# A change to a kernel

A Trainium2 kernel in raw Bass. Each change is traced through the code before it is run; then its result is given, and at the end why.

## The inputs

From the reference program:

~~~python
D_MODEL = 1024
BATCH = 1
SEQ = 512
DEPTH = 1
DEC_BATCH = 8
DEC_SEQ = 8
PAST_LEN = 4096
PAGE_SIZE = 128
EPS = 1e-6
D_FF = ((8 * D_MODEL // 3 + 127) // 128) * 128
GLA_WIDTH = D_MODEL // 2
GLA_HEADS = 4
GLA_DV = GLA_WIDTH // GLA_HEADS
GLA_DK = GLA_DV // 2
GLA_QK_WIDTH = GLA_HEADS * GLA_DK
GLA_GATE_RANK = 16
GLA_TAU = 16.0
GLA_CHUNK = 16
S5_WIDTH = D_MODEL - GLA_WIDTH
S5_P = 16
S5_GROUPS = S5_WIDTH // S5_P
S5_N = 64
S5_DT_MIN = 0.001
S5_DT_MAX = 0.1
MIX_WIDTH = GLA_WIDTH + S5_WIDTH
CROSS_HEADS = 4
CROSS_DH = D_MODEL // CROSS_HEADS
MEM_LEN = 256
IN_SIZES = (GLA_QK_WIDTH, GLA_QK_WIDTH, GLA_WIDTH, GLA_GATE_RANK, GLA_WIDTH, S5_WIDTH)
IN_WIDTH = sum(IN_SIZES)
SPLIT_POINTS = tuple(int(s) for s in np.cumsum(IN_SIZES)[:-1])
kernel_name = "hymba_gla_s5_macaron_decode_step"
~~~

The reference program's inputs, by name, type and shape:

~~~text
x_prompt: float32 [1, 512, 1024]
x_sample: float32 [8, 8, 1024]
state_gla: float32 [1, 8, 4, 64, 128]
state_s5_re: float32 [1, 8, 32, 64]
state_s5_im: float32 [1, 8, 32, 64]
cache_mem_k: float32 [1, 8, 256, 4, 256]
cache_mem_v: float32 [1, 8, 256, 4, 256]
mem_prompt: float32 [1, 256, 1024]
g_ffn1: float32 [1, 1024]
w_ffn1_gu: float32 [1, 1024, 5632]
w_ffn1_down: float32 [1, 2816, 1024]
g_mix: float32 [1, 1024]
w_in: float32 [1, 1024, 2064]
w_gla_gate: float32 [1, 16, 256]
b_gla_gate: float32 [1, 256]
g_gla_out: float32 [1, 128]
s5_lambda_re: float32 [1, 32, 64]
s5_lambda_im: float32 [1, 32, 64]
s5_log_dt: float32 [1, 32]
s5_b_re: float32 [1, 32, 64, 16]
s5_b_im: float32 [1, 32, 64, 16]
s5_c_re: float32 [1, 32, 16, 64]
s5_c_im: float32 [1, 32, 16, 64]
s5_d: float32 [1, 32, 16]
s5_w_glu: float32 [1, 32, 16, 16]
s5_b_glu: float32 [1, 32, 16]
w_out: float32 [1, 1024, 1024]
g_cross: float32 [1, 1024]
g_mem: float32 [1, 1024]
w_cq: float32 [1, 1024, 1024]
w_ckv: float32 [1, 1024, 2048]
w_co: float32 [1, 1024, 1024]
g_ffn2: float32 [1, 1024]
w_ffn2_gu: float32 [1, 1024, 5632]
w_ffn2_down: float32 [1, 2816, 1024]
g_final: float32 [1024]
~~~

## The kernel

This version passes the check below. Parts that the changes do not touch are left out, as marked.

~~~python
import math
from contextlib import ExitStack
import concourse.bass as bass
from concourse import mybir
F32 = mybir.dt.float32
F32R = mybir.dt.float32r
I32 = mybir.dt.int32
ALU = mybir.AluOpType
ACT = mybir.ActivationFunctionType
AX = mybir.AxisListType.X
P = 128
D = 1024
KD = D // P
TP, NB, BT = 512, 8, 8
TS = NB * BT
T = TP + TS
TH = T // 2
NT = (T + P - 1) // P
# ... lines 19 to 32 left out
CD = 256
# ... lines 34 to 38 left out
MW = 10752
C_ID, C_SCAN, C_MASK, C_CHUNK, C_BATCH = 0, P, P + T, P + T + 7 * CH, P + T + 7 * CH + C5P
C_END = C_BATCH + NB
G_FFN1, G_MIX, G_CROSS, G_FFN2, G_FINAL, G_MEM = range(6)
def hymba_kernel(nc, A, O, consts):
    with ExitStack() as ctx:
# ... lines 45 to 50 left out
        def S(name):
            if name not in sems:
                sems[name] = ctx.enter_context(nc.semaphore(name))
            return sems[name]
        cst = sb("cst", [P, C_END])
        ident = cst[:, C_ID:C_ID + P]
# ... lines 57 to 60 left out
        mean_d, mean_dv = sb("mean_d", [P, P]), sb("mean_dv", [P, P])
        gains = sb("gains", [P, 6, KD])
        eps = sb("eps", [P, 1])
# ... lines 64 to 66 left out
        xh = sb("xh", [P, KD, T], F32R)
        xl = sb("xl", [P, KD, T], F32R)
# ... lines 69 to 74 left out
        acc = sb("acc", [P, NT * P])
        sq = sb("sq", [P, 2, T])
        R = sb("R", [P, T])
        gua = sb("gua", [P, 3, T])
        gs, us, act = (gua[:, i, :] for i in range(3))
        mst = sb("mst", [P, 6])
        AR = sb("AR", [P, 16 * T + MW])
        PR = AR[:, 0:16 * T].rearrange("p (f t) -> p f t", t=T)
        MM = AR[:, 16 * T:16 * T + MW]
        def view(base, at, *dims):
            n = 1
            for d in dims:
                n *= d
            v = base[:, at:at + n]
            if len(dims) == 1:
                return v
            names = "abcd"[:len(dims)]
            return v.rearrange(f"p ({' '.join(names)}) -> p {' '.join(names)}",
                               **{k: d for k, d in zip(names[1:], dims[1:])})
        PS = ctx.enter_context(nc.psum_tensor("PS", [P, 8, 512], F32))
        def bank(b, *dims, at=0, rows=P):
            n = 1
            for d in dims:
                n *= d
            v = PS[0:rows, :, :].rearrange("p b n -> p (b n)")[:, b * 512 + at:b * 512 + at + n]
            if len(dims) == 1:
                return v
            names = "abcd"[:len(dims)]
            return v.rearrange(f"p ({' '.join(names)}) -> p {' '.join(names)}",
                               **{k: d for k, d in zip(names[1:], dims[1:])})
# ... lines 105 to 160 left out
        SCp = view(MM, 9600, H, 4, CH)
        SCs = view(Xs, 8192, H, CH)
        oroot = (ge[0][:, 1, :], gk[0][:, 1, :], gq[0][:, 1, :], sq[:, 0, :])
        osq = (gs, ge[0][:, 0, :], gk[0][:, 0, :], gq[0][:, 0, :])
        KVT = view(MM, 0, 16, M)
        KVN = view(MM, 4096, 2, 2 * D)
        mh = yh[:, :, 0:M]
        ml = yl[:, :, 0:M]
        mnat = view(MM, 4096, 2, D)
        msq = view(MM, 6144, D)
        qT = PR[:, 0:8, :]
        PT = view(AR, 8 * T, H, 2, TP)
        KB = [view(Xs, 4096, 2, D), view(Xs, 6144, 2, D), view(MM, 0, 2, D), view(MM, 2048, 2, D)]
        KBT = view(MM, 8192, KD, M)
        pp = view(Xs, 0, H, M)
        att = view(Xs, 1024, 16)
        os = view(Xs, 1040, 2, M)
# ... lines 178 to 184 stand in the diff
            n0 = sum(g["n"] for g in groups)
            groups.append(dict(kind=kind, src=src, n=nblk, K=K, row0=row0, cols=cols, n0=n0, **kw))
        def ffn(which):
            f0 = 0
            for i, nf in enumerate(FGROUPS):
                add("gu", A[f"w_ffn{which}_gu"], 2 * nf, KD, 0, (f0 * P, F + f0 * P, P), f0=f0 + (which - 1) * FT)
                add("down", A[f"w_ffn{which}_down"], KD, nf, f0 * P, (0, P, 2 * P),
                    norm=(1 if which == 1 else 4) if i == 2 else None, half=True)
                f0 += nf
        ffn(1)
        add("proj", A["w_in"], 8, KD, 0, (0, P, 2 * P), f0=0, first=True)
        add("proj", A["w_in"], 8, KD, 0, (D + RANK, D + RANK + P, 2 * P), f0=8)
        add("down", A["w_out"], KD, KD, 0, (0, P, 2 * P), norm=2, half=False)
        add("kv", A["w_ckv"], 16, KD, 0, (0, P, 2 * P))
        add("q", A["w_cq"], KD, KD, 0, (0, P, 2 * P))
        add("down", A["w_co"], KD, KD, 0, (0, P, 2 * P), norm=3, half=False)
        ffn(2)
        W_IN, W_OUT, KV, W_Q, W_O, FFN2 = 6, 8, 9, 10, 11, 12
        gain_of = {0: G_FFN1, 1: G_MIX, 2: G_CROSS, 3: G_FFN2, 4: G_FINAL}
# ... lines 204 to 209 left out
        ps_free = S("ps_free")
        sq_ready, acc_ready = S("sq_ready"), S("acc_ready")
        x_hi, x_lo = S("x_hi"), S("x_lo")
        acc_zero = S("acc_zero")
        ss, rt, r_ready = S("ss"), S("rt"), S("r_ready")
# ... lines 215 to 221 stand in the diff
                self.eng, self.n = eng, {}
            def __call__(self, ins, name, by=1):
                ins.then_inc(S(name), by)
                self.n[name] = self.n.get(name, 0) + by
                self.eng.wait_ge(S(name), self.n[name])
        def chunk(t, k):
            return t[:, bass.ds(k, 1), :].rearrange("p a t -> p (a t)")
        @block.sync
        def _(e):
# ... lines 231 to 233 left out
            for g in groups:
                K, (c0, c1, step) = g["K"], g["cols"]
                src = g["src"][0, g["row0"]:g["row0"] + K * P, :].rearrange("(k p) n -> p k n", p=P)
                def load(i):
                    for par in range(2):
                        e.wait_ge(w_lo, i * 2 + (g["n0"] + par + 1))
                        e.dma_start(raw[:, par, 0:K * P].rearrange("p (k n) -> p k n", k=K),
                                    src[:, :, bass.ds(i * step + (c0, c1)[par], P)]).then_inc(raw_in[par], 16)
                first = 0
                if g is groups[0]:
                    first = 1
                    load(0)
                    e.wait_ge(S("x_tr"), KD)
                    with nc.allow_non_contiguous_dma(reason="16-column rows of w_in, small parameters"):
                        e.dma_start(wzg, A["w_in"][0, :, D:D + RANK].rearrange("(k p) r -> p k r", p=P)).then_inc(S("wzg_in"), 16)
# ... lines 249 to 255 left out
                        for a, nm in enumerate(("s5_b_re", "s5_b_im")):
# ... lines 257 to 262 left out
                        for a, nm in enumerate(("state_s5_re", "state_s5_im")):
# ... lines 264 to 267 left out
                if g is groups[W_O]:
                    first = 1
                    load(0)
                    for n in range(2 * NB):
                        if n < 2:
                            e.wait_ge(mm_done, groups[W_O]["n0"] + 2)
# ... lines 274 to 276 left out
                            e.wait_ge(S("kbt_mm"), 2 * (n - 4) + 2)
                        else:
                            e.wait_ge(S("pvs_mm"), n - 4 - NB + 1)
                        kv_src = A["cache_mem_k" if n < NB else "cache_mem_v"][0, n % NB]
# ... lines 281 to 286 stand in the diff
            e.memset(mean_dv[:], 1.0 / DV).then_inc(s_const, 1)
            e.memset(eps[:], EPS).then_inc(s_const, 1)
            e.memset(one[:], 1.0).then_inc(s_const, 1)
            e.memset(acc[:, T:], 0.0).then_inc(s_const, 1)
            def sums(m):
                if m:
                    e.wait_ge(ss, m)
                    e.wait_ge(acc_ready, 8 * m)
                e.memset(acc[:, 0:T], 0.0).then_inc(acc_zero, 1)
                e.wait_ge(acc_zero, m + 1)
                for k in range(KD):
                    e.wait_ge(sq_ready, 8 * m + k + 1)
                    if 8 * m + k:
                        e.wait_ge(acc_ready, 8 * m + k)
                    e.tensor_tensor(acc[:, 0:T], acc[:, 0:T], sq[:, k % 2, :], ALU.add).then_inc(acc_ready, 1)
            mark = Mark(e)
            TTT, TSC = e.tensor_tensor, e.tensor_scalar
# ... lines 304 to 307 left out
            def poly(o, x, coeffs):
                own(TSC(o, x, coeffs[0], coeffs[1], ALU.mult, ALU.add))
                for c in coeffs[2:]:
                    mul(o, o, x)
                    own(TSC(o, o, c, None, ALU.add))
            def exp(o, x, k, pw):
                own(TSC(x, x, 88.0, -87.0, ALU.min, ALU.max))
                own(TSC(k, x, 1.4426950408889634, ROUND, ALU.mult, ALU.add))
                own(TSC(k, k, -ROUND, None, ALU.add))
# ... lines 317 to 429 left out
            e.wait_ge(mm_done, groups[W_IN]["n0"] + 2)
            e.memset(TT, 0.0).then_inc(S("tt_zero"), 1)
            e.wait_ge(mm_done, groups[W_OUT]["n0"] + 2)
# ... lines 433 to 435 left out
            e.wait_ge(ps_free, groups[W_OUT]["n0"] + 2)
# ... lines 437 to 445 left out
            for lv, hs in enumerate(LEVELS):
                TL, b = T if hs <= 4 else TP, (lv + 1) % 2
                e.wait_ge(S("e_ok"), lv + 1)
                if lv >= 1:
                    e.wait_ge(S("lev_mm"), lv)
                    e.wait_ge(S("ktok_mm"), NT)
                mark(TTT(gk[b][:, :, 0:TL], PR[:, 2:4, 0:TL], ge[b][:, :, 0:TL], ALU.mult), "lev_k")
                if lv == 0:
                    e.wait_ge(S("vtok_mm"), NT)
                    mark(e.memset(vtok[TS:P, NT - 1, :], 0.0), "v_zero")
# ... lines 456 to 458 left out
            e.wait_ge(mm_done, groups[W_O]["n0"] + 2)
            mark(e.memset(qz, 0.0), "qz_own")
            e.wait_ge(ps_free, groups[W_O]["n0"] + 2)
# ... lines 462 to 467 left out
            sums(3)
            sums(4)
        @block.tensor
        def _(e):
# ... lines 472 to 478 stand in the diff
                for i in range(K):
                    k = (first_k + i) % K
                    if ready:
                        e.wait_ge(ready[0], ready[1] + i + 1)
                    for wi, (w, x) in enumerate(((wh, xa), (wh, xb), (wl, xa))):
                        for j in range(parts):
# ... lines 485 to 499 stand in the diff
                        dense(i * 2 + (g["n0"] + par), par, g["K"], xa, xb, **kw)
            def mean_squares(src, mean, b):
                mm(bank(b, 512), mean[:], src[:, 0:512])
                return mm(bank(b + 1, T - 512), mean[:], src[:, 512:T])
            def rms(m):
                e.wait_ge(acc_ready, 8 * (m + 1))
                mean_squares(acc, mean_d, 4).then_inc(ss, 1)
# ... lines 507 to 509 left out
            for k in range(KD):
                if k >= 2:
                    e.wait_ge(x_ev, k - 1)
                for j in range(NT):
                    w = min(P, T - j * P)
                    last = e.transpose(bank(4 + 2 * (k % 2), w, at=j * P), xin[0:w, j, k * P:(k + 1) * P],
                                       ident[0:w, 0:w])
                last.then_inc(S("x_tr"), 1)
            def s5_turn():
                e.wait_ge(S("d_s5"), 16 * 12)
                e.transpose(bank(4, G), nat2[0:G, 0, :], ident[0:G, 0:G])
                e.transpose(bank(4, G, at=G), nat2[0:G, 1, :], ident[0:G, 0:G]).then_inc(S("lam_mm"), 1)
                for j in range(4):
                    last = e.transpose(bank(5, P, at=j * P), nat[:, j, :], ident)
                last.then_inc(S("c_mm"), 1)
                e.wait_ge(S("x0n_in"), 64)
                for j in range(2):
                    e.transpose(bank(6, P, at=j * P), x0n[:, j, :], ident)
                    last = e.transpose(bank(6, P, at=256 + j * P), x0sn[:, j, :], ident)
                last.then_inc(S("x0_mm"), 1)
            def s5_matrices():
                e.wait_ge(S("wt_ok"), 1)
                for r in range(8):
                    if r >= 2:
                        e.wait_ge(S("win_ok"), r - 1)
                    for j in range(4):
                        last = e.transpose(bank(4 + r % 2, P, at=j * P), WT[:, 4 * r + j, :, :].rearrange("p s q -> p (s q)"), ident)
                    last.then_inc(S("win_mm"), 1)
                e.wait_ge(S("ca_ok"), 1)
                for r in range(8):
                    if r >= 2:
                        e.wait_ge(S("kt_ok"), r - 1)
                    for j in range(4):
                        g = 4 * r + j
                        last = mm(bank(6 + r % 2, P, at=j * P, rows=P5), Bb[:, g, :],
                                  CA[:, g, 0:L5, :].rearrange("p j q -> p (j q)"))
                    last.then_inc(S("kt_mm"), 1)
                e.wait_ge(S("win_ok"), 8)
                e.wait_ge(S("kt_ok"), 8)
            def ffn_pe(first, m):
# ... lines 550 to 556 stand in the diff
                        s5_turn()
                    dense_group(first + 2 * i + 1, yh, yl, ready=(hid_lo, done))
# ... lines 559 to 565 stand in the diff
                for j in range(2):
                    last = mm(bank(6 + j, TH, rows=RANK), wzg[:, k, :], h[:, k, j * TH:(j + 1) * TH],
                              start=k == 0, stop=k == KD - 1)
            last.then_inc(S("zg_mm"), 1)
            e.wait_ge(ps_free, groups[W_OUT]["n0"] + 2)
            for s in range(L5):
                if s >= 2:
                    e.wait_ge(S("ut_ok"), s - 1)
                for j in range(4):
                    last = e.transpose(bank(s % 2, P, at=j * P, rows=C5), PR[:, 12 + j, s::L5], ident)
                last.then_inc(S("ut_mm"), 1)
            e.wait_ge(S("ut_ok"), L5)
            for r in range(5):
                if r >= 2:
                    e.wait_ge(S("u2_ok"), r - 1)
                for j in range(7 * r, min(G, 7 * r + 7)):
                    last = e.transpose(bank(2 + r % 2, C5, at=(j % 7) * C5),
                                       UT[:, j, :, :].rearrange("p s q -> p (s q)"), ident[0:C5, 0:C5])
# ... lines 584 to 588 left out
            for i in range(2):
                for j in range(2):
                    last = mm(bank(2 * i + j, TH), wgate[0:RANK, i * P:(i + 1) * P], zg[0:RANK, j * TH:(j + 1) * TH])
            last.then_inc(S("z_mm"), 1)
            for r in range(5):
                if r >= 2:
                    e.wait_ge(S("d_ok"), r - 1)
                for j in range(7 * r, min(G, 7 * r + 7)):
                    at = (j % 7) * C5
# ... lines 598 to 621 left out
            e.transpose(bank(2, P, at=2 * P, rows=G), sm[:, 14, :], ident).then_inc(S("s1_mm"), 1)
# ... lines 623 to 645 left out
            for r in range(len(LEVELS) + 1):
# ... lines 647 to 663 left out
                if r == 0:
                    e.wait_ge(S("ke_ok"), 1)
                    e.wait_ge(S("vtok_ok"), NT)
# ... lines 667 to 673 left out
                    e.wait_ge(S("ktok_ok"), NT)
# ... lines 675 to 696 left out
            for f in range(2):
                for hh in range(2):
                    hd, a = 2 * f + hh, hh * DK
                    B = 4 * f + 2 * hh
                    for c in range(1, NCH):
                        mm(bank(B, CH, at=c * CH), Sall[a:a + DK, f, c, :], gq[1][a:a + DK, f, c * CH:(c + 1) * CH],
                           start=(c == 1), stop=False, skip_group_check=True)
                    for b in range(NB):
                        t0 = TP + b * BT
                        mm(bank(B, BT, at=t0), S0[a:a + DK, f, b, :], gq[1][a:a + DK, f, t0:t0 + BT],
                           start=(b == 0), stop=False, skip_group_check=True)
                    for j in range(NT):
                        w = min(P, T - j * P)
                        last = mm(bank(B, w, at=j * P), vtok[:, j, hd * DV:(hd + 1) * DV], SC[:, hd, j, 0:w],
# ... lines 711 to 717 left out
            dense_group(W_OUT, yh, yl, ready=(S("mix_ok"), 0), first_k=4)
            e.wait_ge(S("mem_ok"), 2)
            e.wait_ge(mm_done, groups[KV]["n0"] + 2)
            for k in range(KD):
                if k >= 2:
                    e.wait_ge(S("memx_lo"), k - 1)
                for j in range(2):
                    last = e.transpose(bank(4 + k % 2, P, at=j * P), mnat[:, j, k * P:(k + 1) * P], ident)
                last.then_inc(S("memt_mm"), 1)
            dense_group(KV, yh, yl, ready=(S("memx_lo"), 0), width=M, parts=1)
            e.wait_ge(ps_free, groups[W_Q]["n0"] + 2)
            for r in range(8):
                if r >= 2:
                    e.wait_ge(S("nat_ok"), r - 1)
                for j in range(4):
# ... lines 733 to 739 stand in the diff
                    for f in range(2):
                        last = mm(bank(4 * (1 - j % 2), M, at=hd * M), qT[:, 2 * hd + f, j * P:(j + 1) * P],
                                  KVT[:, 2 * hd + f, :], start=f == 0, stop=f == 1)
                last.then_inc(S("s_mm"), 1)
            prompt_scores(0)
            for j in range(4):
# ... lines 746 to 752 left out
                for hd in range(H):
                    for f in range(2):
                        last = e.transpose(bank(6, P, at=(2 * hd + f) * P), pp[:, hd, f * P:(f + 1) * P], ident)
                last.then_inc(S("pt_mm"), 1)
            e.wait_ge(S("pt_ok"), 4)
            for f in range(8):
                if f >= 2:
                    e.wait_ge(S("pv_lo"), f - 1)
                for j in range(2):
                    last = mm(bank(4 + f % 2, TP), KVN[:, j, D + f * P:D + (f + 1) * P], PT[:, f // 2, j, :],
# ... lines 763 to 781 left out
            for b in range(NB):
                for half in range(2):
                    e.wait_ge(S(("kbt_a", "kbt_v")[half]), b + 1)
                    for hd in (2 * half, 2 * half + 1):
                        for f in range(2):
                            last = mm(PS[32 * hd:32 * hd + 32, 6 + b // 4, 0:M], qz[:, 2 * hd + f, b, :],
# ... lines 788 to 796 left out
            for c in range(2):
# ... lines 798 to 800 left out
                for b in range(4 * c, 4 * c + 4):
                    e.wait_ge(S(f"kb_in{b % 4}"), 16 * (b // 4 + 3))
                    for hd in range(H):
                        for j in range(2):
                            last = mm(PS[32 * hd:32 * hd + 32, c, 0:CD], PTz[:, j, hd, b, :],
# ... lines 806 to 808 left out
            for c in range(2):
                e.wait_ge(S("os_ok"), c + 1)
                for f in range(2):
                    last = e.transpose(bank(2 + c, P, at=f * P), os[:, c, f * P:(f + 1) * P], ident)
                last.then_inc(S("ost_mm"), 1)
# ... lines 814 to 828 stand in the diff
            def conv(gi, i, par):
                n0, K = groups[gi]["n0"], groups[gi]["K"]
                e.wait_ge(raw_in[par], i * 16 + (n0 // 2 * 16 + 16))
                e.wait_ge(mm_done, i * 2 + (n0 + par + 1))
                e.activation(wh[:, par, 0:K * P], raw[:, par, 0:K * P], ACT.Copy).then_inc(w_hi, 1)
            def group(gi, body, hook=None):
                g = groups[gi]
                def step(i, last, hook=None):
# ... lines 837 to 847 stand in the diff
                with e.Fori(1 if hook else 0, g["n"] // 2 - 1) as i:
                    step(i, False)
                step(g["n"] // 2 - 1, True)
            def norm_in(m, i, par):
                e.wait_ge(acc_ready, i * 2 + (8 * m + par - 1))
                k = i * 2 + par
                if m < 4:
# ... lines 855 to 863 stand in the diff
                    def hidden(i, n, par, g=g):
                        if par == 0:
                            e.wait_ge(g_scaled, i + (g["f0"] + 1))
                            e.activation(act[:], gs[:], ACT.Silu).then_inc(g_act, 1)
                        else:
                            e.wait_ge(hid, i + (g["f0"] + 1))
                            e.activation(chunk(yh, i), us[:], ACT.Copy).then_inc(hid_hi, 1)
                    def down(i, n, par, d=d):
                        if d["norm"] is not None:
                            e.wait_ge(ps_free, n + 3)
                            norm_in(d["norm"], i, par)
                    group(gi + 2 * i, hidden, hook=(lambda: rms(m)) if i == 0 else None)
                    group(gi + 2 * i + 1, down)
            def nothing(i, n, par):
                pass
            with nc.allow_non_contiguous_dma(reason="gains, 4 KB each"):
                for i, name in enumerate(("g_ffn1", "g_mix", "g_cross", "g_ffn2", "g_final", "g_mem")):
                    g = A[name] if name == "g_final" else A[name][0]
                    e.dma_start(gains[:, i, :], g.rearrange("(k p) -> p k", p=P)).then_inc(s_load, 16)
# ... lines 883 to 885 left out
            for k in range(KD):
                e.wait_ge(x_ev, k + 1)
                e.activation(xh[:, k, :], h[:, k, :], ACT.Copy, scale=gains[:, G_FFN1, k:k + 1]).then_inc(x_hi, 1)
                if k >= 2:
                    e.wait_ge(acc_ready, k - 1)
                e.activation(sq[:, k % 2, :], h[:, k, :], ACT.Square).then_inc(sq_ready, 1)
            ffn(0, 0)
            for r in range(8):
                e.wait_ge(S("win_mm"), r + 1)
                e.activation(Win[:, 4 * r:4 * r + 4, :], bank(4 + r % 2, 4, P), ACT.Copy).then_inc(S("win_ok"), 1)
# ... lines 896 to 901 left out
            with nc.allow_non_contiguous_dma(reason="16 columns a row"):
                e.wait_ge(S("tt_zero"), 2)
                for gi in range(8):
                    e.dma_start(wglu[16 * gi:16 * gi + 16, :, 16 * gi:16 * gi + 16],
                                A["s5_w_glu"][0].rearrange("(j g) p q -> g p j q", j=4)[gi]).then_inc(S("glu_in"), 16)
            for s in range(L5):
                e.wait_ge(S("ut_mm"), s + 1)
                e.activation(UT[:, :, s, :], bank(s % 2, G, P5, rows=C5), ACT.Copy).then_inc(S("ut_ok"), 1)
# ... lines 910 to 913 left out
            for half in range(2):
                gg = slice(16 * half, 16 * half + 16)
                e.wait_ge(S("scan_ok"), 1)
                e.activation(zin[0:64, gg, :], zz[64:128, gg, :], ACT.Copy).then_inc(S("swap_a"), 1)
            e.wait_ge(S("s1_ok"), 1)
            e.wait_ge(S("swap_a"), 2)
            for r in range(8):
                e.wait_ge(S("y_mm"), r + 1)
                for t in range(2):
                    e.activation(Y2[:, 4 * t:4 * t + 4, 64 * r:64 * r + 64].rearrange("p t (g q) -> p g t q", g=4),
                                 bank(r, 4, L5, P5, rows=C5)[:, :, 4 * t:4 * t + 4, :], ACT.Gelu_apprx_tanh).then_inc(S("y_g"), 1)
            for f in range(4):
# ... lines 926 to 928 left out
                e.activation(sig.rearrange("p (a t) -> p a t", a=2), PS[:, 2 * (f % 2):2 * (f % 2) + 2, 0:TH], ACT.Sigmoid,
                             bias=bglu[:, f:f + 1]).then_inc(S("sig_ok"), 1)
                e.wait_ge(S("so_ok"), f + 1)
                e.activation(yh[:, 4 + f, :], og, ACT.Copy).then_inc(S("mix_hi"), 1)
            e.wait_ge(S("s1o_ok"), 1)
            for a, nm in enumerate(("re", "im")):
# ... lines 935 to 937 left out
                e.dma_start(O[f"s5_{nm}_p"][0, 0], s1o[0:G, 2, 64 * a:64 * a + 64]).then_inc(s5_out, 16)
# ... lines 939 to 941 left out
            for j in range(NT):
                w = min(P, T - j * P)
                e.wait_ge(S("vtok_mm"), j + 1)
                e.activation(vtok[0:w, j, :], bank(6 + j % 2, 512, rows=w), ACT.Copy).then_inc(S("vtok_ok"), 1)
            e.wait_ge(S("ke_rel"), 2)
            e.activation(ge[0], ge[0], ACT.Exp, scale=1.0 / TAU).then_inc(S("ke_exp"), 1)
            for j in range(NT):
                w = min(P, T - j * P)
                e.wait_ge(S("ktok_mm"), j + 1)
                e.activation(ktok[0:w, j, :], bank(6 + j % 2, 2 * P, rows=w), ACT.Copy).then_inc(S("ktok_ok"), 1)
            for lv, hs in enumerate(LEVELS):
# ... lines 953 to 956 left out
                e.activation(d, d, ACT.Exp, scale=-1.0 / TAU).then_inc(S("e_ok"), 1)
            e.wait_ge(S("lev_q"), len(LEVELS) - 1)
            e.wait_ge(S("lev_k"), len(LEVELS) - 1)
            e.activation(ge[1], zb, ACT.Exp, scale=1.0 / TAU).then_inc(S("eb_ok"), 1)
# ... lines 961 to 967 left out
            for hd in range(H):
                e.activation(oroot[hd], oroot[hd], ACT.Exp, scale=-0.5).then_inc(S("ort"), 1)
            for hd in range(H):
                e.activation(PR[:, 8 + hd, :], PR[:, 8 + hd, :], ACT.Silu).then_inc(S("rs_ok"), 1)
            for hd in range(H):
                e.wait_ge(S("og_ok"), hd + 1)
                e.activation(yh[:, hd, :], us[:] if hd % 2 else act[:], ACT.Copy).then_inc(S("mix_hi"), 1)
            e.wait_ge(S("st_ok"), 1)
            e.wait_ge(S("snew_ok"), 1)
            for f in range(2):
                e.dma_start(O["gla_p"][0, 0, 2 * f:2 * f + 2].rearrange("q d e -> (q d) e"), Sall[:, f, NCH, :]).then_inc(gla_out, 16)
                e.dma_start(O["gla_s"][0, :, 2 * f:2 * f + 2].rearrange("b q d e -> (q d) b e"), Snew[:, f, :, :]).then_inc(gla_out, 16)
# ... lines 980 to 982 left out
            def norm2(i, n, par):
                e.wait_ge(ps_free, n + 3)
                norm_in(2, i, par)
            def memory_squares():
# ... lines 987 to 989 left out
                e.activation(mst[:, 2:4], mst[:, 0:2], ACT.Sqrt, bias=eps[:], scale=1.0 / D).then_inc(S("mrt"), 1)
            group(W_OUT, norm2, hook=memory_squares)
            e.wait_ge(mm_done, groups[KV]["n0"] + 2)
            for k in range(KD):
                e.wait_ge(S("memt_mm"), k + 1)
                e.activation(mh[:, k, :], bank(4 + k % 2, M), ACT.Copy, scale=gains[:, G_MEM, k:k + 1]).then_inc(S("memx_hi"), 1)
            group(KV, nothing)
            e.wait_ge(S("nat_ok"), 8)
            for j in range(2):
                for a, nm in enumerate(("mem_k", "mem_v")):
                    e.dma_start(O[nm][0, 0, j * P:(j + 1) * P].rearrange("m h d -> m (h d)"),
                                KVN[:, j, a * D:(a + 1) * D]).then_inc(kv_out, 16)
            group(W_Q, nothing, hook=lambda: rms(2))
            def softmax(r, w):
# ... lines 1004 to 1006 left out
                for hd in range(H):
                    e.activation(pp[0:w, hd, :], bank(4 * (1 - r % 2), H, M, rows=w)[:, hd, :], ACT.Exp, bias=att[0:w, 4 + hd:5 + hd],
                                 scale=CD ** -0.5, accum_out=att[0:w, 8 + hd:9 + hd]).then_inc(S("exp_ok"), 1)
            def softmax_decode(c):
                e.wait_ge(S("mx_ok"), 5 + c)
                e.activation(pp[:, c, :], bank(6 + c, M), ACT.Exp, bias=att[:, 4 + c:5 + c],
                             scale=CD ** -0.5, accum_out=att[:, 8 + c:9 + c]).then_inc(S("exp_ok"), 1)
            for r in range(4):
                softmax(r, P)
            for f in range(8):
                e.wait_ge(S("pv_mm"), f + 1)
                e.activation(yh[:, f, 0:TP], bank(4 + f % 2, TP), ACT.Copy).then_inc(S("pv_hi"), 1)
            e.wait_ge(kv_out, 64)
            for b in range(NB):
# ... lines 1021 to 1023 left out
                e.activation(KBT[:, 0:4, :].rearrange("p f m -> p (f m)"), bank(0, 1024), ACT.Copy).then_inc(S("kbt_a"), 1)
# ... lines 1025 to 1027 left out
            for c in range(2):
                e.wait_ge(S("ost_mm"), c + 1)
                e.activation(yh[:, :, TP + 32 * c:TP + 32 * c + 32].rearrange("p (h f) t -> p f h t", f=2),
                             bank(2 + c, 2, H, 32), ACT.Copy).then_inc(S("pvs_hi"), 1)
            def norm3(i, n, par):
                e.wait_ge(ps_free, n + 3)
# ... lines 1034 to 1047 stand in the diff
            mark = Mark(e)
            TTT, TSC, STT, CP = e.tensor_tensor, e.tensor_scalar, e.scalar_tensor_tensor, e.tensor_copy
            def own(ins):
                mark(ins, "dve_own")
            def conv(gi, i, par):
# ... lines 1053 to 1059 stand in the diff
                    if hook:
                        hook()
                    e.wait_ge(mm_done, i * 2 + (g["n0"] + 3))
                    body(i, i * 2 + g["n0"], 0)
                    if not last:
# ... lines 1065 to 1072 stand in the diff
                    step(i, False)
                step(g["n"] // 2 - 1, True)
            def halves(b):
                return PS[:, b:b + 2, 0:TH]
            def two(ap):
                return ap.rearrange("p (a t) -> p a t", a=2)
            def norm_in(m, i, par):
                k = i * 2 + par
                if m < 4:
                    e.wait_ge(x_hi, i * 2 + (8 * m + par + 1))
                    STT(chunk(xl, k), chunk(h, k), gains[:, gain_of[m], bass.ds(k, 1)], chunk(xh, k).bitcast(F32),
                        ALU.mult, ALU.subtract).then_inc(x_lo, 1)
            def inverse(root, square, tmp, name):
                own(e.reciprocal(root, root))
                newton(root, square, tmp, name)
            def newton(root, square, tmp, name):
                own(STT(tmp, root, -0.5, root, ALU.mult, ALU.mult))
                own(STT(tmp, square, EPS, tmp, ALU.add, ALU.mult))
# ... lines 1091 to 1106 stand in the diff
                    def hidden(i, n, par, g=g):
                        if par == 0:
                            TTT(two(gs[:]), halves(0), two(R[:]), ALU.mult).then_inc(g_scaled, 1)
                            e.wait_ge(g_scaled, i + (g["f0"] + 1))
                            e.sem_inc(ps_free, 1)
                        else:
                            TTT(two(us[:]), halves(2), two(R[:]), ALU.mult).then_inc(ps_free, 1)
                            e.wait_ge(ps_free, n + 3)
                            e.wait_ge(g_act, i + (g["f0"] + 1))
                            TTT(us[:], us[:], act[:], ALU.mult).then_inc(hid, 1)
                            e.wait_ge(hid, i + (g["f0"] + 1))
                            e.wait_ge(hid_hi, i + (g["f0"] + 1))
                            TTT(chunk(yl, i), us[:], chunk(yh, i).bitcast(F32), ALU.subtract).then_inc(hid_lo, 1)
# ... lines 1120 to 1126 stand in the diff
                own(TTT(sm[:, 12:14, :], sm[:, 7:9, :], sm[:, 7:9, :], ALU.mult))
                own(TTT(sm[:, 14, :], sm[:, 12, :], sm[:, 13, :], ALU.add))
                mark(e.reciprocal(sm[:, 14, :], sm[:, 14, :]), "prep_in")
                e.wait_ge(S("c_mm"), 1)
                cc = bank(5, G, P5)
                mark(CP(cU[0:64], cc[0:64]), "prep_in")
                mark(TSC(cU[64:128], cc[64:128], -1.0, None, ALU.mult), "prep_in")
                mark(TSC(cV[0:64], cc[64:128], -1.0, None, ALU.mult), "prep_in")
                mark(TSC(cV[64:128], cc[0:64], -1.0, None, ALU.mult), "prep_in")
                e.wait_ge(S("x0_mm"), 1)
                mark(CP(x0, bank(6, NB, G)), "prep_in")
                mark(CP(x0s, bank(6, NB, G, at=256)), "prep_in")
            e.sem_inc(w_lo, 2)
            e.sem_inc(mm_done, 2)
            e.sem_inc(ps_free, 2)
            conv(0, 0, 0)
            def x_low(k):
                e.wait_ge(x_hi, k + 1)
                STT(xl[:, k, :], h[:, k, :], gains[:, G_FFN1, k:k + 1], xh[:, k, :].bitcast(F32), ALU.mult, ALU.subtract).then_inc(x_lo, 1)
            for k in range(KD):
                e.wait_ge(S("x_tr"), k + 1)
                mark(CP(h[:, k, :], bank(4 + 2 * (k % 2), T)), "x_ev")
# ... lines 1149 to 1152 left out
            x_low(KD - 1)
# ... lines 1154 to 1162 left out
            def proj(f0, scales):
                def body(i, n, par):
                    f = i * 2 + (f0 + par)
                    TTT(two(chunk(PR, f)), halves(2 * par), two(R[:]), ALU.mult).then_inc(ps_free, 1)
# ... lines 1167 to 1263 left out
            e.wait_ge(S("ktok_ok"), NT)
            e.wait_ge(S("vtok_ok"), NT)
# ... lines 1266 to 1276 left out
            for b in range(NB):
                for f in range(2):
# ... lines 1279 to 1281 left out
                    own(STT(Snew[:, f, b, :], S0[:, f, b, :], ge[1][:, f, t1:t1 + 1],
# ... lines 1283 to 1285 left out
            for hd in range(H):
                e.wait_ge(S("o_mm"), hd + 1)
                mark(CP(oT[:, hd, :], bank(4 * (hd // 2) + 2 * (hd % 2), T)), "o_sb")
# ... lines 1289 to 1291 left out
            for hd in range(H):
                e.wait_ge(S("oss_mm"), hd + 1)
                e.wait_ge(S("ort"), hd + 1)
                newton(oroot[hd], bank(2 * hd, T), gs[:], "orr_ok")
                og2 = us[:] if hd % 2 else act[:]
                mark(STT(og2, oT[:, hd, :], ggla[:, 0:1], oroot[hd], ALU.mult, ALU.mult), "ous_ok")
# ... lines 1298 to 1301 left out
            split_mix(H - 1)
            def memory_scale():
                e.wait_ge(S("mrt"), 1)
                own(TSC(mst[:, 0:2], mst[:, 0:2], 1.0 / D, None, ALU.mult))
# ... lines 1306 to 1312 stand in the diff
                    ALU.mult, ALU.subtract).then_inc(S("memx_lo"), 1)
            def kv(i, n, par):
                CP(chunk(KVT, i * 2 + par), bank(2 * par, M)).then_inc(ps_free, 1)
            group(KV, kv)
            for r in range(8):
                e.wait_ge(S("nat_mm"), r + 1)
                mark(CP(KVN[:, r // 4, (r % 4) * 512:(r % 4 + 1) * 512], bank(4 + r % 2, 512)), "nat_ok")
            group(W_Q, proj(0, False), hook=lambda: rms(2))
            def softmax(r, w):
                e.wait_ge(S("s_mm"), r + 1)
                own(e.tensor_reduce(att[0:w, 0:4], bank(4 * (1 - r % 2), H, M, rows=w), AX, ALU.max))
                mark(TSC(att[0:w, 4:8], att[0:w, 0:4], -(CD ** -0.5), None, ALU.mult), "mx_ok")
                e.wait_ge(S("exp_ok"), H * (r + 1))
                own(e.reciprocal(att[0:w, 12:16], att[0:w, 8:12]))
                for hd in range(H):
                    own(TSC(pp[0:w, hd, :], pp[0:w, hd, :], att[0:w, 12 + hd:13 + hd], None, ALU.mult))
                e.sem_inc(S("p_ok"), 1)
                e.wait_ge(S("pt_mm"), r + 1)
            for r in range(4):
                softmax(r, P)
                mark(CP(PT[:, :, :, r * P:(r + 1) * P].rearrange("p h j t -> p (h j) t"), bank(6, 8, P)), "pt_ok")
# ... lines 1334 to 1336 left out
            def decode_max(c):
                e.wait_ge(S("ssm_mm"), 8 * (c + 1))
                own(e.tensor_reduce(att[:, c:c + 1], bank(6 + c, M), AX, ALU.max))
                mark(TSC(att[:, 4 + c:5 + c], att[:, c:c + 1], -(CD ** -0.5), None, ALU.mult), "mx_ok")
            def decode_probs(c):
                e.wait_ge(S("exp_ok"), 4 * H + c + 1)
                own(e.reciprocal(att[:, 12 + c:13 + c], att[:, 8 + c:9 + c]))
                mark(TSC(pp[:, c, :], pp[:, c, :], att[:, 12 + c:13 + c], None, ALU.mult), "p_ok")
            def decode_turned(c):
                e.wait_ge(S("pt_mm"), 5 + c)
                e.wait_ge(S("ptz_zero"), 1)
                for q in range(4):
                    own(CP(PTz[:, :, :, 4 * c + q, BT * q:BT * q + BT], bank(4 + c, 2, H, 4, BT)[:, :, :, q, :]))
                e.sem_inc(S("pt_ok"), 1)
            for b in range(NB):
# ... lines 1352 to 1354 left out
                mark(CP(KBT[:, 4:8, :].rearrange("p f m -> p (f m)"), bank(2, 1024)), "kbt_v")
# ... lines 1356 to 1363 left out
            for c in range(2):
                e.wait_ge(S("pvs_mm"), 4 * (c + 1))
                mark(CP(os[:, c, :], bank(c, M)), "os_ok")
            for c in range(2):
                e.wait_ge(S("pvs_hi"), c + 1)
# ... lines 1369 to 1385 stand in the diff
        "g_cross", "g_mem", "w_cq", "w_ckv", "w_co", "g_ffn2", "w_ffn2_gu", "w_ffn2_down", "g_final"]
_OUTS = [("y_p", (1, TP, D)), ("y_s", (NB, BT, D)), ("gla_p", (1, 1, H, DK, DV)), ("s5_re_p", (1, 1, G, N5)),
         ("s5_im_p", (1, 1, G, N5)), ("mem_k", (1, 1, M, H, CD)), ("mem_v", (1, 1, M, H, CD)),
         ("gla_s", (1, NB, H, DK, DV)), ("s5_re_s", (1, NB, G, N5)), ("s5_im_s", (1, NB, G, N5))]
# ... lines 1390 to 1401 left out
def kernel(**inputs):
# ... lines 1403 to 1407 left out
    arrays, A, O = {}, {}, {}
    for name in _INS:
        a = _np.ascontiguousarray(inputs[name])
        arrays[f"in_{name}"] = a
        A[name] = nc.dram_tensor(f"in_{name}", a.shape, _mybir.dt.from_np(a.dtype), kind="ExternalInput").ap()
    c = constants()
    arrays["in_constants"] = c
    consts = nc.dram_tensor("in_constants", c.shape, _mybir.dt.float32, kind="ExternalInput").ap()
    for name, shape in _OUTS:
        O[name] = nc.dram_tensor(f"out_{name}", shape, _mybir.dt.float32, kind="ExternalOutput").ap()
# ... lines 1418 to 1420 left out
~~~

## The check

Each version is built for the chip and then run in the instruction-level simulator with its race detector on. The run must end, and the outputs must be finite and agree with the reference within bounds. A version can fail by a data race, a semaphore race, a deadlock, NaN or inf, wrong values, a read of memory that it has not written, or a refusal by the build. The simulator fills memory that was never written with NaN and refuses most reads of bytes that still belong to an earlier tile. The race detector takes semaphore waits and drains, with what follows from them, as order. Queue order serves between TensorE's matmuls and transposes, except in the row-tile case below; on another engine it does not order a compute instruction's write after an earlier compute instruction's read, whatever the distance. It also counts as data races, when nothing orders them, two engines on one PSUM bank and 32-partition quadrant, reads included; two matmuls from different row tiles of one tiling mode into one bank and quadrant; and two Pool instructions in which different Q7 cores both read or both write the same 16 partitions, the cores being counted from each operand's start partition. A wait on an engine's compute instruction covers its earlier compute instructions. Most reads of SBUF or PSUM bytes last written under another tensor's name are refused, padding included.

## Change 1, to the kernel above

~~~diff
--- before.py
+++ after.py
@@ -178,7 +178,9 @@
         qz = view(Xs, 2048, KD, NB, 4 * BT)
         PTz = view(MM, 4096, 2, H, NB, 4 * BT)
         yy = PR[:, 0:8, :]
-        yo = view(MM, 0, 2, D)
+        YB = (4, 6, 0, 4, 6)
+        yo = view(MM, 0, NT, D)
+        yst = view(MM, NT * D, 3, NT)
         xin = view(MM, 0, NT, D)
         groups = []
         def add(kind, src, nblk, K, row0, cols, **kw):
@@ -215,7 +217,7 @@
         g_scaled, g_act, u_scaled, hid, hid_hi, hid_lo = (S(n) for n in (
             "g_scaled", "g_act", "u_scaled", "hid", "hid_hi", "hid_lo"))
         gla_out, s5_out, kv_out = S("gla_out"), S("s5_out"), S("kv_out")
-        y_out = [S("y_out0"), S("y_out1")]
+        y_out = S("y_out")
         block = ctx.enter_context(nc.Block())
         class Mark:
             def __init__(self, eng):
@@ -281,6 +283,12 @@
                         e.dma_start(KB[n % 4], kv_src.rearrange("(j p) h d -> p j (h d)", p=P)).then_inc(S(f"kb_in{n % 4}"), 16)
                 with e.Fori(first, g["n"] // 2) as i:
                     load(i)
+            for n, j in enumerate((0, 1, 2, 3, 4)):
+                w = min(P, T - j * P)
+                e.wait_ge(S("yo_a" if j % 2 else "yo_d"), j // 2 + 1)
+                dst = O["y_p"][0, j * P:(j + 1) * P, :] if j < 4 else O["y_s"].rearrange("b t d -> (b t) d")
+                e.dma_start(dst, yo[0:w, j, :]).then_inc(y_out, 16)
+            e.wait_ge(y_out, 16 * NT)
         @block.gpsimd
         def _(e):
             e.memset(mean_d[:], 1.0 / D).then_inc(s_const, 1)
@@ -472,7 +480,7 @@
             mark = Mark(e)
             def mm(out, lhsT, rhs, start=True, stop=True, **kw):
                 return e.matmul(out, lhsT, rhs, start=start, stop=stop, **kw)
-            def dense(n, par, K, xa, xb, width=TH, parts=2, ready=None, first_k=0):
+            def dense(n, par, K, xa, xb, width=TH, parts=2, ready=None, first_k=0, inside=None):
                 e.wait_ge(w_lo, n + 3)
                 e.wait_ge(ps_free, n + 1)
                 last = None
@@ -485,15 +493,15 @@
                             last = mm(bank(2 * par + j, width), w[:, par, k * P:(k + 1) * P],
                                       x[:, k, j * width:(j + 1) * width],
                                       start=(i == 0 and wi == 0), stop=(i == K - 1 and wi == 2))
+                    if inside and i == K - 3:
+                        inside()
                 last.then_inc(mm_done, 1)
-            def dense_group(gi, xa, xb, ready=None, after_first=None, **kw):
+            def dense_group(gi, xa, xb, ready=None, in_first=None, **kw):
                 g = groups[gi]
                 first = 0
-                if ready or after_first:
+                if ready or in_first:
                     first = 1
-                    dense(g["n0"], 0, g["K"], xa, xb, ready=ready, **kw)
-                    if after_first:
-                        after_first()
+                    dense(g["n0"], 0, g["K"], xa, xb, ready=ready, inside=in_first, **kw)
                     dense(g["n0"] + 1, 1, g["K"], xa, xb, **kw)
                 with e.Fori(first, g["n"] // 2) as i:
                     for par in range(2):
@@ -550,7 +558,7 @@
                 done = groups[first]["f0"]
                 for i, nf in enumerate(FGROUPS):
                     if i == 0:
-                        dense_group(first, xh, xl, ready=(x_lo, 8 * m), after_first=lambda: rms(m))
+                        dense_group(first, xh, xl, ready=(x_lo, 8 * m), in_first=lambda: rms(m))
                     else:
                         dense_group(first + 2 * i, xh, xl)
                     if first == 0 and i == 0:
@@ -559,7 +567,7 @@
                     done += nf
             ffn_pe(0, 0)
             s5_matrices()
-            dense_group(W_IN, xh, xl, ready=(x_lo, 8), after_first=lambda: rms(1))
+            dense_group(W_IN, xh, xl, ready=(x_lo, 8), in_first=lambda: rms(1))
             dense_group(W_IN + 1, xh, xl)
             e.wait_ge(S("wzg_ok"), 1)
             for k in range(KD):
@@ -733,7 +741,7 @@
                     last = e.transpose(bank(4 + r % 2, P, at=j * P), KVT[:, 4 * (r % 4) + j, (r // 4) * P:(r // 4 + 1) * P], ident)
                 last.then_inc(S("nat_mm"), 1)
             e.wait_ge(S("nat_ok"), 8)
-            dense_group(W_Q, xh, xl, ready=(x_lo, 16), after_first=lambda: rms(2))
+            dense_group(W_Q, xh, xl, ready=(x_lo, 16), in_first=lambda: rms(2))
             e.wait_ge(ps_free, groups[W_O]["n0"] + 2)
             def prompt_scores(j):
                 for hd in range(H):
@@ -814,15 +822,27 @@
             e.wait_ge(S("pvs_lo"), 2)
             dense_group(W_O, yh, yl)
             ffn_pe(FFN2, 3)
-            rms(4)
+            def turn_out(j, k0, k1):
+                w = min(P, T - j * P)
+                for k in range(k0, k1):
+                    e.wait_ge(S("yy_ok"), k + 1)
+                    last = e.transpose(bank(YB[j], P, at=k * P, rows=w), yy[:, k, j * P:j * P + w], ident)
+                return last
+            e.wait_ge(ss, 4)
+            e.wait_ge(r_ready, 4)
+            turn_out(0, 0, KD - 1)
+            turn_out(1, 0, KD - 1)
+            e.wait_ge(ps_free, groups[-1]["n0"] + groups[-1]["n"] + 2)
+            turn_out(2, 0, KD - 1)
+            e.wait_ge(acc_ready, 8 * 5)
             for j in range(NT):
-                if j >= 2:
-                    e.wait_ge(S("yo_ok"), j - 1)
-                w = min(P, T - j * P)
-                for k in range(KD):
-                    e.wait_ge(S("yy_ok"), k + 1)
-                    last = e.transpose(bank(2 * (j % 2), P, at=k * P, rows=w), yy[:, k, j * P:j * P + w], ident)
-                last.then_inc(S("y_tr"), 1)
+                last = mm(bank(2, 1, at=j), acc[:, j * P:(j + 1) * P], mean_d[:, 0:1])
+            last.then_inc(ss, 1)
+            for j in range(3):
+                turn_out(j, KD - 1, KD).then_inc(S("y_tr"), 1)
+            for j in range(3, NT):
+                e.wait_ge(S("yo_d" if j == 3 else "yo_a"), 1)
+                turn_out(j, 0, KD).then_inc(S("y_tr"), 1)
         @block.scalar
         def _(e):
             mark = Mark(e)
@@ -837,11 +857,15 @@
                     conv(gi, i, 1)
                     if hook:
                         hook()
-                    body(i, i * 2 + g["n0"], 0)
+                    early = hook or g["kind"] == "down"
+                    if not early:
+                        body(i, i * 2 + g["n0"], 0)
                     if not last:
                         conv(gi, i + 1, 0)
                     elif gi + 1 < len(groups):
                         conv(gi + 1, 0, 0)
+                    if early:
+                        body(i, i * 2 + g["n0"], 0)
                     body(i, i * 2 + (g["n0"] + 1), 1)
                 if hook:
                     step(0, False, hook)
@@ -855,9 +879,13 @@
                     e.activation(chunk(xh, k), chunk(h, k), ACT.Copy,
                                  scale=gains[:, gain_of[m], bass.ds(k, 1)]).then_inc(x_hi, 1)
                 e.activation(sq[:, par, :], chunk(h, k), ACT.Square).then_inc(sq_ready, 1)
+                if m == 4:
+                    e.activation(chunk(yy, k), chunk(h, k), ACT.Copy,
+                                 scale=gains[:, G_FINAL, bass.ds(k, 1)]).then_inc(S("yy_ok"), 1)
             def rms(m):
                 e.wait_ge(ss, m + 1)
-                e.activation(R[:], bank(4, T), ACT.Sqrt, bias=eps[:]).then_inc(rt, 1)
+                mark(e.activation(R[:], bank(4, T), ACT.Ln, bias=eps[:]), "act_own")
+                e.activation(R[:], R[:], ACT.Exp, scale=-0.5).then_inc(rt, 1)
             def ffn(gi, m):
                 for i in range(len(FGROUPS)):
                     g, d = groups[gi + 2 * i], groups[gi + 2 * i + 1]
@@ -1034,14 +1062,13 @@
                 norm_in(3, i, par)
             group(W_O, norm3)
             ffn(FFN2, 3)
-            rms(4)
-            for j in range(NT):
-                w = min(P, T - j * P)
-                e.wait_ge(S("yo_ok"), j + 1)
-                dst = O["y_p"][0, j * P:(j + 1) * P, :] if j < 4 else O["y_s"].rearrange("b t d -> (b t) d")
-                e.dma_start(dst, yo[0:w, j % 2, :]).then_inc(y_out[j % 2], 16)
-            e.wait_ge(y_out[0], 16 * 3)
-            e.wait_ge(y_out[1], 16 * 2)
+            e.wait_ge(ss, 5)
+            mark(e.activation(yst[:, 0, :], bank(2, NT), ACT.Ln, bias=eps[:]), "act_own")
+            e.activation(yst[:, 0, :], yst[:, 0, :], ACT.Exp, scale=-0.5).then_inc(rt, 1)
+            for j in (1, 3):
+                e.wait_ge(S("yst_ok"), 1)
+                e.wait_ge(S("y_tr"), j + 1)
+                e.activation(yo[:, j, :], bank(YB[j], D), ACT.Copy, scale=yst[:, 0, j:j + 1]).then_inc(S("yo_a"), 1)
             e.wait_ge(s5_out, 16 * 6)
         @block.vector
         def _(e):
@@ -1053,7 +1080,7 @@
                 n0, K = groups[gi]["n0"], groups[gi]["K"]
                 e.wait_ge(w_hi, i * 2 + (n0 + par + 1))
                 TTT(wl[:, par, 0:K * P], raw[:, par, 0:K * P], wh[:, par, 0:K * P].bitcast(F32), ALU.subtract).then_inc(w_lo, 1)
-            def group(gi, body, hook=None):
+            def group(gi, body, hook=None, after=None):
                 g = groups[gi]
                 def step(i, last, hook=None):
                     conv(gi, i, 1)
@@ -1065,8 +1092,12 @@
                         conv(gi, i + 1, 0)
                     elif gi + 1 < len(groups):
                         conv(gi + 1, 0, 0)
+                    if after:
+                        after(i, i * 2 + g["n0"], 0)
                     e.wait_ge(mm_done, i * 2 + (g["n0"] + 4))
                     body(i, i * 2 + (g["n0"] + 1), 1)
+                    if after:
+                        after(i, i * 2 + (g["n0"] + 1), 1)
                 if hook:
                     step(0, False, hook)
                 with e.Fori(1 if hook else 0, g["n"] // 2 - 1) as i:
@@ -1091,16 +1122,20 @@
                 mark(STT(root, tmp, 1.5, root, ALU.add, ALU.mult), name)
             def rms(m):
                 e.wait_ge(rt, m + 1)
-                inverse(R[:], bank(4, T), gs[:], "r_ready")
+                newton(R[:], bank(4, T), gs[:], "r_ready")
             def down(g):
                 def body(i, n, par):
                     k = i * 2 + par
                     hk = chunk(h, k)
                     STT(two(hk), halves(2 * par), 0.5 if g["half"] else 1.0, two(hk), ALU.mult, ALU.add).then_inc(ps_free, 1)
-                    if g["norm"] is not None:
-                        e.wait_ge(ps_free, n + 3)
-                        norm_in(g["norm"], i, par)
                 return body
+            def normed(g):
+                def after(i, n, par):
+                    e.wait_ge(ps_free, n + 3)
+                    norm_in(g["norm"], i, par)
+                return after if g["norm"] is not None else None
+            def down_group(gi, hook=None):
+                group(gi, down(groups[gi]), hook=hook, after=normed(groups[gi]))
             def ffn(gi, m):
                 for i in range(len(FGROUPS)):
                     g = groups[gi + 2 * i]
@@ -1120,7 +1155,7 @@
                     group(gi + 2 * i, hidden, hook=(lambda: rms(m)) if i == 0 else None)
                     if gi == 0 and i == 0:
                         s5_turned()
-                    group(gi + 2 * i + 1, down(groups[gi + 2 * i + 1]))
+                    down_group(gi + 2 * i + 1)
             def s5_turned():
                 e.wait_ge(S("lam_mm"), 1)
                 mark(CP(sm[:, 7:9, :], bank(4, 2, G)), "prep_in")
@@ -1306,7 +1341,7 @@
                 inverse(mst[:, 2:4], mst[:, 0:2], mst[:, 4:6], "mst_ok")
                 for j in range(2):
                     mark(TSC(mnat[:, j, :], mnat[:, j, :], mst[:, 2 + j:3 + j], None, ALU.mult), "mem_ok")
-            group(W_OUT, down(groups[W_OUT]), hook=memory_scale)
+            down_group(W_OUT, hook=memory_scale)
             for k in range(KD):
                 e.wait_ge(S("memx_hi"), k + 1)
                 STT(ml[:, k, :], bank(4 + k % 2, M), gains[:, G_MEM, k:k + 1], mh[:, k, :].bitcast(F32),
@@ -1369,17 +1404,14 @@
                 tt = slice(TP + 32 * c, TP + 32 * c + 32)
                 mark(TTT(yl[:, :, tt].rearrange("p (h f) t -> p f h t", f=2), bank(2 + c, 2, H, 32),
                          yh[:, :, tt].bitcast(F32).rearrange("p (h f) t -> p f h t", f=2), ALU.subtract), "pvs_lo")
-            group(W_O, down(groups[W_O]))
+            down_group(W_O)
             ffn(FFN2, 3)
-            rms(4)
-            for k in range(KD):
-                mark(STT(yy[:, k, :], h[:, k, :], gains[:, G_FINAL, k:k + 1], R[:], ALU.mult, ALU.mult), "yy_ok")
-            for j in range(NT):
+            e.wait_ge(rt, 5)
+            newton(yst[:, 0, :], bank(2, NT), yst[:, 1, :], "yst_ok")
+            for j in (0, 2, 4):
                 w = min(P, T - j * P)
                 e.wait_ge(S("y_tr"), j + 1)
-                if j >= 2:
-                    e.wait_ge(y_out[j % 2], 16 * (j // 2))
-                mark(CP(yo[0:w, j % 2, :], bank(2 * (j % 2), D, rows=w)), "yo_ok")
+                mark(TSC(yo[0:w, j, :], bank(YB[j], D, rows=w), yst[0:w, 0, j:j + 1], None, ALU.mult), "yo_d")
 _INS = ["x_prompt", "x_sample", "state_gla", "state_s5_re", "state_s5_im", "cache_mem_k", "cache_mem_v", "mem_prompt",
         "g_ffn1", "w_ffn1_gu", "w_ffn1_down", "g_mix", "w_in", "w_gla_gate", "b_gla_gate", "g_gla_out", "s5_lambda_re",
         "s5_lambda_im", "s5_log_dt", "s5_b_re", "s5_b_im", "s5_c_re", "s5_c_im", "s5_d", "s5_w_glu", "s5_b_glu", "w_out",
~~~

### Trace

1. The diff, hunk by hunk.
 - Views: `yo` becomes MM 0..5120 (five slots), `yst` is MM 5120..5135, and `YB` lists start banks.
 - `y_out` becomes one semaphore.
 - Sync gains five output DMAs and a final wait.
 - `dense` gains `inside`, and `dense_group` runs rms in the first block after `i == K - 3`. Callers are ffn_pe, W_IN and W_Q.
 - The PE tail has partial transposes into banks 4-7 and 0-1, plus five one-column matmuls into bank 2.
 - Scalar `group` may run the next conv before body 0. `norm_in` writes `yy` at m=4. `rms` uses Ln and Exp. The tail scales tiles 1 and 3.
 - Vector `group` gains `after`, and norms move behind the next conv. `rms` drops the reciprocal. The tail scales tiles 0, 2 and 4.

2. Sizes: T=576, NT=5, TH=288, KD=8. AR ends with MW=10752 words, and 5120+15=5135 fits. `cst`, AR and PS do not grow.
 The regions under `yo` held KB, KVT, KVN and PTz, all under the name AR. The first `yo` or `yst` write follows ss=5, which follows every dense block in the PE queue. The PE reads are therefore covered. The K/V output DMA from KVN was waited by `e.wait_ge(kv_out, 64)` on scalar before W_O. Closed.

3. Can `inside` break the open sum? In block par 0 the group is open in banks 0 and 1. At K=8 it fires after i=5, and `mean_squares(acc, mean_d, 4)` writes banks 4 and 5. The Trainium skill's PSUM page limits a first_mm clear to its own bank and quadrants, so the bits of banks 0 and 1 survive. `last` inside `dense` still names the i=7 matmul, so `mm_done` is correct.

4. Does `inside` deadlock? It waits `acc_ready >= 8*(m+1)`, which needs all eight squares. Those need h chunks from the previous down group (or x_ev for m=0). Neither waits on the new block's mm_done. For m=1 the Pool sum needs ss>=1, posted earlier. The x_lo values 8m+7 and 8m+8 come from vector's `after`, which precedes its wait for the new block. No printed line makes a sum wait for the new block. Lines 317 to 429 on Pool are left out. The printed Pool waits nearby ask for groups' n0+2, meaning earlier blocks only.

5. Are banks 4 and 5 free at the earlier rms?
 - m=0: chunk 6 of x is read from bank 4 by vector, and only x_lo>=6 has been waited. acc_ready 8 requires the scalar square of k=7, which waited x_ev 8. That covers vector's bank 4 copy.
 - m=1: `win_ok` 8 is waited by PE, which closes s5_matrices.
 - m=2: `nat_ok` 8 is waited.
 - m=3: the cross phase reads were followed by pvs_lo and W_O.
 All closed.

6. Scalar order in a down group: `conv(gi, i + 1, 0)` waits mm_done >= 2(i+1)+n0+1. For i=0 that is n0+3, so block n0 is done with two initial counts.
 Vector at i=0 runs body 0 (ps_free n0+3), then conv(…,1,0), which needs w_hi from the scalar conv. Then `after` needs x_hi from scalar body 0, which needs ps_free n0+3. The chain is scalar conv, scalar body, vector after. Body 0 on vector needs mm_done only. There is no cycle.
 Last trip i=3: conv(gi+1,0,0) waits n0+9, again the par 0 block of that trip. The w_hi and w_lo order is the same on both engines. In the final group no next conv exists.

7. Early body with a hook, gu group: scalar runs conv(0,1), rms, conv(1,0), body 0. conv(1,0) needs block n0, whose last matmuls follow the ss post. Vector's conv(0,1) precedes its rms, so PE par 1 has its weights. g_act arrives after g_scaled, and vector waits for it in body 1. The second hook, memory_squares, is posted before conv(1,0), so memory_scale does not wait on it. Closed.

8. Rms values: Ln writes R and `mark(..., "act_own")` waits for completion. Exp with scale -0.5 gives (ms+eps)^-0.5. `newton` forms tmp=-0.5*root^2, then times (square+EPS), then (tmp+1.5)*root, which is one correct step. Bank 4 is read by Ln before rt and by vector after rt, so the two engines do not overlap. The memory path keeps Sqrt and `inverse`. Closed.

9. `yy` at m=4: scalar writes h*g_final for chunk k, after ps_free n+3 says vector wrote h chunk k. Old PR 0..7 readers (qT) finished before W_O's mm_done values. yy_ok totals 8. `chunk` indexes the view with ds, as it does for KVT.

10. PE tail, bank ownership. `r_ready` 4 ends both reads of banks 4 and 5. Tile 0 then takes 4,5 and tile 1 takes 6,7, idle since the cross phase. ps_free n0+n+2 is the final total with the initial 2, so banks 0-3 are released. Tile 2 takes 0,1 and the statistics take bank 2.
 Tile 3 reuses 4,5 after yo_d>=1 (vector read tile 0). Tile 4 reuses 6,7 after yo_a>=1 (scalar read tile 1). Each bank has one reader at a time.

11. Statistics: out [128,1] = acc block^T times 1/D, giving the mean square of token j*128+p on partition p. For j=4, columns 576..639 come from the Pool memset `acc[:, T:]`, which precedes acc_ready increments on that engine. Those rows give Ln(eps), which is finite. Each matmul overwrites its own column, so clearing bits loses no data. ss becomes 5, and the wait acc_ready 40 equals five rounds of eight.

12. Tail counts. rt is 4 plus 1, so vector's wait for 5 fits. Scalar reads bank 2 before rt, vector after. `yst_ok` 1 precedes the scalar scales, and vector's own mark waits precede its own.
 PE posts y_tr 1, 2, 3. Vector tile 0 gives yo_d=1 and scalar tile 1 gives yo_a=1. PE posts y_tr 4 and then 5. Vector waits 1, 3, 5 and scalar 2, 4. No wait needs a later post.

13. Operands: scalar Copy with a [P,1] scale reads PSUM 1024 wide, and vector TSC takes one PSUM tensor and an SBUF pointer. Tile 4 uses 64 rows on both sides. Sync waits yo_d 1, yo_a 1, yo_d 2, yo_a 2, yo_d 3 for j=0..4, matching j//2+1. `y_out` is waited only at the full 80, so the skill's DMA warning about partial counts on a shared semaphore does not bite.

14. Weighing: no fault was found. The riskiest new access is rms(0) writing bank 4 after only six x_lo. It is closed by the scalar's `e.wait_ge(x_ev, k + 1)` ahead of the eighth square, which acc_ready 8 carries to PE. Left-out Pool and scalar lines leave some doubt. The forecast is that the run ends with correct outputs.

Verdict before the run: it passes the check (chance of passing: 88 in 100).

### Result

The version passed the check. It also gave the right result on a Trainium2 chip.

## Why change 1 passed

A near version produced NaN or inf:

~~~text
NonfiniteError: dt.float32@PS_set+1024:[[4096, 128], [1, 5]]_acted has 32 nan elements, 5%
~~~

From that version to this one:

~~~diff
--- before.py
+++ after.py
@@ -837,6 +837,5 @@
             e.wait_ge(acc_ready, 8 * 5)
             for j in range(NT):
-                w = min(P, T - j * P)
-                last = mm(bank(2, 1, at=j, rows=w), acc[:, j * P:j * P + w], mean_d[:, 0:1])
+                last = mm(bank(2, 1, at=j), acc[:, j * P:(j + 1) * P], mean_d[:, 0:1])
             last.then_inc(ss, 1)
             for j in range(3):
~~~

The easiest place to break was the last statistic. Scalar reads `bank(2, NT)` over all 128 partitions, 128 × 5 = 640 values. Tile 4 holds only T - 512 = 64 tokens.

The passing line gives matmul j=4 the whole block `acc[:, j * P:(j + 1) * P]`, so its output fills all 128 rows of column 4. Tokens 576 to 639 come from `e.memset(acc[:, T:], 0.0)`, and `sums` rewrites only `acc[:, 0:T]`. Rows 64 to 127 therefore get mean 0, and `ACT.Ln` with bias `eps` sees 1e-6, which is finite.

The near version used `rows=w` with w=64. Rows 64 to 127 of column 4 kept older data, likely from the last par 1 block, which wrote `bank(2, width)` with width 288. The transposes before the statistic go to banks 4 to 7 and 0 to 1.

The message fits. `PS_set+1024` is bank 2 (2 × 512), the pattern is the Ln operand, and 32 of 640 is 5%. That is half of the 64 stale values, likely the negative ones, whose logarithm is NaN. The deciding rule comes from the code and the message: every element a logarithm reads must hold a value it accepts, padding rows included.

The trace in hindsight. The forecast was right. Step 11 decided it: full-width output, zeroed columns 576 to 639 and a finite Ln(eps). The near version kept the memset but lacked the full-width output, so the zeroed columns never reached bank 2. Steps 3, 10 and 12 close the other real risks: separate banks for the inner rms, bank hand-over, and the tail counts. Step 4 is wrong in one detail: it credits x_lo 8m+7 and 8m+8 to vector's `after`, but for m=0 they come from `x_low`, which also waits on no new block.

Step 14 named rms(0) on bank 4 as riskiest; its closing line, `e.wait_ge(x_ev, k + 1)`, holds. Step 4 rested partly on left-out Pool lines and said so. Steps 5 (m=3) and 9 leaned on partly left-out cross-phase code without saying so. The pass settles those doubts for this version in the simulator, and the chip run gave the right result.

To carry over. When a change computes a statistic per tile and applies a logarithm over all 128 partitions, check that the short last tile's matmul writes every row read, and that the padding fed to it was set to a value the function accepts.
